# A change to a kernel

A Trainium2 kernel in raw Bass. Each change is traced through the code before it is run; then its result is given, and at the end why.

## The inputs

From the reference program:

~~~python
D_MODEL = 1024
BATCH = 1
SEQ = 512
DEPTH = 2
N_A = DEPTH // 2
N_B = DEPTH - N_A
EPS = 1e-6
D_FF = ((8 * D_MODEL + 3 * 256 - 1) // (3 * 256)) * 256
SSM_EXPAND = 2
D_INNER = SSM_EXPAND * D_MODEL
SSM_HEADDIM = 64
SSM_HEADS = D_INNER // SSM_HEADDIM
SSM_STATE = 128
SSM_GROUPS = 4
SSM_HPG = SSM_HEADS // SSM_GROUPS
CONV_W = 4
SSD_CHUNK = 256
D_XBC = D_INNER + 2 * SSM_GROUPS * SSM_STATE
D_SSM_IN = D_INNER + D_XBC + SSM_HEADS
NSA_HEADS = 16
NSA_KV_HEADS = 4
NSA_GROUP = NSA_HEADS // NSA_KV_HEADS
NSA_HEAD_DIM = 64
CMP_BLOCK = 32
CMP_STRIDE = 16
CMP_HIDDEN = 256
SEL_BLOCK = 64
N_SEL = 16
WINDOW = 512
Q_BLOCK = 128
N_BRANCH = 3
D_NSA_Q = NSA_HEADS * NSA_HEAD_DIM + NSA_HEADS * N_BRANCH
D_KV = 6 * NSA_KV_HEADS * NSA_HEAD_DIM
ROPE_THETA = 500000.0
ROT_DIMS = NSA_HEAD_DIM // 4
DEPTH_2 = 1
CHUNK = 64
GDN_HEADS = 4
GDN_HEAD_DIM = 128
GDN_WIDTH = GDN_HEADS * GDN_HEAD_DIM
GDN_CONV = 4
SB_HEADS = 8
SB_HEAD_DIM = 64
SB_WIDTH = SB_HEADS * SB_HEAD_DIM
def setup_inputs(seed=0):
    out = dict(first_inputs(seed))
    for name, value in second_inputs(seed + 1).items():
        if name != "x":
            out[name + "_2"] = value
    return out
def setup_inputs(seed=0):
    import zlib
    import numpy as np
    out = dict(_drawn_inputs(seed))
    spreads = {}
    factors = {'cmp_pos_k': 6.69,
     'norm_mix_pre_2': 4.022,
     'gdn_norm_w_2': 59.022,
     'norm_mix_post_2': 19.195,
     'norm_ffn_pre_2': 54.252,
     'norm_ffn_post_2': 103.796}
    for name, (base, spread) in spreads.items():
        noise = np.random.default_rng([zlib.crc32(name.encode()), seed]).standard_normal(out[name].shape)
        drawn = base * np.exp(spread * noise) if base else spread * noise
        out[name] = __import__('jax').numpy.asarray(drawn.astype(out[name].dtype))
    for name, factor in factors.items():
        out[name] = (out[name] * factor).astype(out[name].dtype)
    return out
~~~

## The kernel

This version passes the check below. Parts that the changes do not touch are left out, as marked.

~~~python
from contextlib import ExitStack, contextmanager
import numpy as np
import concourse.bass as bass
from concourse import mybir
ALU = mybir.AluOpType
ACT = mybir.ActivationFunctionType
AX = mybir.AxisListType
F32 = mybir.dt.float32
F32R = mybir.dt.float32r
P = 128
T = 512
D = 1024
KC = D // P
TT = T // P
EPS = 1e-6
D_FF, D_INNER, SSM_HEADS, SSM_GROUPS = 2816, 2048, 32, 4
XS_TILES = D_INNER // P
D_FF_2 = 4096
SLOTS = 4
# ... lines 20 to 23 left out
    w_in, w_out, groups = f"ffn_w_in.{layer}", f"ffn_w_out.{layer}", [(0, 8), (8, 8), (16, 6)]
    hidden = [[(w_in, 0, KC, c0 + (g0 + t) * P, P) for t in range(n) for c0 in (0, D_FF)] for g0, n in groups]
    outs = [[(w_out, g0, n, o * P, P) for o in range(KC)] for g0, n in groups]
    return hidden[0] + hidden[1] + outs[0] + hidden[2] + outs[1] + outs[2]
def relu2_units():
    hidden = [[("w_ff1_2.0", 0, KC, (8 * g + t) * P, P) for t in range(8)] for g in range(4)]
    outs = [[("w_ff2_2.0", 8 * g, 8, o * P, P) for o in range(KC)] for g in range(4)]
    return hidden[0] + hidden[1] + outs[0] + hidden[2] + outs[1] + hidden[3] + outs[2] + outs[3]
def unit_list():
    units, at = [], {}
    def part(name, more):
        at[name] = len(units)
        units.extend(more)
    ssm = "ssm_w_in.0"
# ... lines 38 to 63 left out
def column_list():
    cols = [("c", 8), ("mod_b0", 48), ("kv_mod_b", 16), ("mod_b1", 48), ("conv_w", 4 * 24), ("conv_b", 24),
# ... lines 66 to 71 left out
    at = 0
# ... lines 73 to 76 left out
NCOLS = column_list()
# ... lines 78 to 80 left out
NCMP = 31
class Links:
    def __init__(self, eng, sem):
        self.eng, self.sem, self.n, self.more = eng, sem, 0, 0
# ... lines 85 to 93 left out
def loop(eng, count, links, per):
    with eng.Fori(0, count) as i:
        start = links.n if links else 0
        if links:
            links.more = i * per
        yield i
    if links:
        assert links.n - start == per, (links.n - start, per)
        links.n, links.more = start + count * per, 0
def build(nc, dram):
    units, at = unit_list()
    NU = len(units)
    with ExitStack() as ctx:
        def sem(name):
            return ctx.enter_context(nc.semaphore(name))
        def sbuf(name, width, dt=F32, scope=ctx, parts=P):
            return scope.enter_context(nc.sbuf_tensor(name, [parts, width], dt))
        def bank(name):
            return ctx.enter_context(nc.psum_tensor(name, [P, T], F32))
        cols = sbuf("cols", NCOLS)
# ... lines 114 to 116 left out
        w_hi = [sbuf(f"w_hi{i}", D, F32R) for i in range(SLOTS)]
        w_lo = [sbuf(f"w_lo{i}", D, F32R) for i in range(SLOTS)]
# ... lines 119 to 123 left out
        sq = sbuf("sq", 2 * T)
        tn = sbuf("tn", 2 * T)
        rt = sbuf("rt", 8)
        diag = sbuf("diag", T)
        h_hi = sbuf("h_hi", KC * T, F32R)
        h_lo = sbuf("h_lo", KC * T, F32R)
        G = [bank("G0"), bank("G1")]
        NRM = bank("NRM")
        STAT = bank("STAT")
        B4, B5, B6, B7 = bank("B4"), bank("B5"), bank("B6"), bank("B7")
        stat = STAT[:, 0:4]
        modp = B7[:, 0:112]
        def col(name, i=0, parts=P, n=1):
            a = COLS[name][0] + i
            return cols[0:parts, a:a + n]
# ... lines 139 to 142 left out
        ones1 = col("ones")
        loaded, cols_ready = sem("loaded"), sem("cols_ready")
        raw_ready = [sem(f"raw_ready{i}") for i in range(SLOTS)]
        hi_done, lo_done, unit_done = sem("hi_done"), sem("lo_done"), sem("unit_done")
        mod_ready, mod_used, mod_summed, mod_reduced, mod_done = (
            sem("mod_ready"), sem("mod_used"), sem("mod_summed"), sem("mod_reduced"), sem("mod_done"))
        sq_done, sq_used, root_done, diag_done, rb_done = (
            sem("sq_done"), sem("sq_used"), sem("root_done"), sem("diag_done"), sem("rb_done"))
        tn_done, hh_done, hl_done, x_done = sem("tn_done"), sem("hh_done"), sem("hl_done"), sem("x_done")
# ... lines 152 to 163 stand in the diff
        for name, w in (("h_mix0", 8), ("ssm", 16), ("h_ffn0", 8), ("ffn0", 22), ("h_kv", 8), ("h_mix1", 8),
                        ("h_ffn1", 8), ("ffn1", 22), ("h_mix2", 8), ("gdn", 4), ("sc", 4),
                        ("mix2", 8), ("h_ffn2", 8), ("ffn2", 32)):
            splits[name] = k
            k += w
        outputs, k = {}, 0
# ... lines 170 to 175 stand in the diff
        _s = {}
        def S(name):
            if name not in _s:
                _s[name] = sem(name)
            return _s[name]
        def load_unit(sp, i, j, wait=True):
            if wait:
                sp.wait_ge(lo_done, SLOTS * i + j - SLOTS + 1)
            sp.dma_start(raw[j][:, :], dram["units"][bass.ds(i * P * SLOTS + j * P, P), :]).then_inc(raw_ready[j], 16)
        def prep(act, u, i=0):
            s = u % SLOTS
            if u >= NU:
                return
            act.wait_ge(raw_ready[s], i * 16 + 16 * (u // SLOTS + 1))
            if u >= SLOTS:
                act.wait_ge(unit_done, i * SLOTS + u - SLOTS + 1)
            act.activation(w_hi[s][:, :], raw[s][:, :], ACT.Identity).then_inc(hi_done, 1)
        def split(pool, u, i=0):
            s = u % SLOTS
            pool.wait_ge(hi_done, i * SLOTS + u + 1)
            if u >= SLOTS:
                pool.wait_ge(unit_done, i * SLOTS + u - SLOTS + 1)
            pool.tensor_tensor(w_lo[s][:, :], raw[s][:, :], w_hi[s][:, :].bitcast(F32), ALU.subtract).then_inc(lo_done, 1)
        def product(pe, u, hi, lo, i=0, out=None, m=P, blocks=range(KC), src=0, inc=True):
            s = u % SLOTS
            out = G[u % 2] if out is None else out
            pe.wait_ge(lo_done, i * SLOTS + u + 1)
            n = 0
            for k in blocks:
                c = slice((src + n) * T, (src + n + 1) * T)
                for q, (a, b) in enumerate(((w_hi, hi), (w_hi, lo), (w_lo, hi))):
                    ins = pe.matmul(out[0:m, :], a[s][:, k * P:k * P + m], b[:, c],
                                    start=(n == 0 and q == 0), stop=(n == len(blocks) - 1 and q == 2))
# ... lines 209 to 214 stand in the diff
            g = i + g
            act.wait_ge(mod_used, g)
            act.dma_start(mod_w[:, :], dram["modw"][bass.ds(g * P, P), :]).then_inc(mod_ready, 16)
        def mod_first_load(act, g):
            if g >= 3:
                act.wait_ge(mod_used, g - 2)
            act.dma_start(mod_first[g % 3], dram["modw"][g * P:(g + 1) * P, :]).then_inc(mod_first_ready[g % 3], 16)
        def mod_sum(v, link, g, i=0, first=False):
            g = i + g
            src = mod_first[g % 3] if first else mod_w[:, :]
# ... lines 225 to 237 left out
        def mod_reduce(pe, g, i=0):
            g = i + g
            pe.wait_ge(mod_used, g + 1)
            for b in range(2):
                ins = pe.matmul(modp[:, bass.ds(g * 2 + b, 1)] if not isinstance(g, int) else modp[:, 2 * g + b:2 * g + b + 1],
                                mod_acc[:, b * P:(b + 1) * P], ones1, start=True, stop=True)
            ins.then_inc(mod_reduced, 1)
# ... lines 245 to 255 left out
        def stat_square(act, q, src):
            if q >= 2:
                act.wait_ge(sq_used, q - 1)
            act.activation(sq[:, (q % 2) * T:(q % 2 + 1) * T], src, ACT.Square).then_inc(sq_done, 1)
        def stat_sums(pe, n, q0, count):
            if n:
                pe.wait_ge(root_done, n)
            for q in range(q0, q0 + count):
                pe.wait_ge(sq_done, q + 1)
                for c in range(TT):
                    a = (q % 2) * T + c * P
                    ins = pe.matmul(stat[:, c:c + 1], sq[:, a:a + P], ones1, start=(q == q0 and c == 0),
                                    stop=(q == q0 + count - 1), skip_group_check=True)
                ins.then_inc(sq_used, 1)
        def stat_root(act, n, q_end, width):
            act.wait_ge(sq_used, q_end)
            if n:
                act.wait_ge(diag_done, n)
            act.activation(rt[:, 0:4], stat, ACT.Sqrt, bias=col("eps"), scale=1.0 / width).then_inc(root_done, 1)
# ... lines 275 to 287 left out
        def h_vector(v, n, k0, bcol, dst=None, late=None):
            hi, lo = dst or (h_hi, h_lo)
# ... lines 290 to 305 left out
        def h_scalar(act, k0, bcol, free, hi=None):
            hi = hi or h_hi
            for i in range(KC):
                k = k0 + i
                act.wait_ge(tn_done, k + 1)
                act.activation(hi[:, i * T:(i + 1) * T], tn[:, (k % 2) * T:(k % 2 + 1) * T], ACT.Identity,
                               bias=bcol(i)).then_inc(hh_done, 1)
        def modcol(c0):
            return lambda i: mod[:, c0 + i:c0 + i + 1]
        def full_ready(v, k):
            if k >= 2:
                v.wait_ge(hh_done, k - 1)
                v.wait_ge(hl_done, k - 1)
        def part_high(act, k, dst, i):
            act.wait_ge(tn_done, k + 1)
            act.activation(dst[:, i * T:(i + 1) * T], tn[:, (k % 2) * T:(k % 2 + 1) * T], ACT.Identity).then_inc(hh_done, 1)
        def part_low(v, k, dst, i, hi=None):
            hi = u_hi[u_lo.index(dst)] if hi is None else hi
            v.wait_ge(hh_done, k + 1)
            v.tensor_tensor(dst[:, i * T:(i + 1) * T], tn[:, (k % 2) * T:(k % 2 + 1) * T],
                            hi[:, i * T:(i + 1) * T].bitcast(F32), ALU.subtract).then_inc(hl_done, 1)
        def add_output(v, u, count, dst, first, i=0):
            unit_ready(v, u, i)
            if first:
# ... lines 330 to 341 stand in the diff
            gate_times_gain(v, link, name, gate, nth) if gate is not None else link(v.tensor_copy(amul[:, :], col(name, n=8)))
            stat_diag(v, link, n)
            v.wait_ge(rb_done, n + 1)
            for i in range(KC):
                c = slice(i * T, (i + 1) * T)
                link(v.scalar_tensor_tensor(y[:, c], y[:, c], amul[:, i:i + 1], NRM[:, :], ALU.mult, ALU.mult))
                v.tensor_tensor(x[:, c], x[:, c], y[:, c], ALU.add).then_inc(x_done, 1)
        def pre_scalar(act, name, xs, k0, bcol):
            n, q0 = norms[name]
            for i in range(KC):
                act.wait_ge(x_done, xs + i + 1)
# ... lines 353 to 367 left out
        def ffn_tensor(pe, u0, groups, per, k0, y0, mods=None):
            hidden = outs = 0
            for kind, g, n, du in ffn_steps(groups, per):
                u1, m0 = u0 + du, mod_at(mods, hidden, outs)
                if kind == "H":
# ... lines 373 to 390 stand in the diff
                    pe.wait_ge(tn_done, k0 + hidden)
                    pe.wait_ge(sa_done, sa0(k0) + hidden + 1)
                    with loop(pe, 2, None, 0) as i:
                        for j in range(4):
                            pe.wait_ge(yo_done, i * 4 + y0 + outs + j - 1)
# ... lines 396 to 399 left out
        def ffn_scalar(act, u0, groups, per, k0, y0, name, mods=None):
            hidden = outs = 0
            for kind, g, n, du in ffn_steps(groups, per):
                u1, m0 = u0 + du, mod_at(mods, hidden, outs)
                if kind == "H":
                    body = SLOTS // per
                    with loop(act, n // body, None, 0) as i:
                        for j in range(body):
# ... lines 408 to 414 left out
                            act.activation(sq[:, s], G[(u1 + j * per) % 2][:, :],
                                           ACT.Silu if per == 2 else ACT.Relu).then_inc(sa_done, 1)
                            act.wait_ge(tn_done, i * body + k + 1)
                            act.activation(u_hi[g % 2][:, bass.ds(i * (body * T) + j * T, T)], tn[:, s],
# ... lines 419 to 441 stand in the diff
                if kind == "H":
                    body = SLOTS // per
                    with loop(v, n // body, link, 7 * body if mods is not None else 0) as i:
                        for j in range(body):
                            if mods is not None:
                                mod_sum(v, link, m0 + j, i * body)
                            k = k0 + hidden + j
                            s = slice((k % 2) * T, (k % 2 + 1) * T)
                            v.wait_ge(sa_done, i * body + sa0(k0) + hidden + j + 2)
                            v.wait_ge(hl_done, i * body + k - 1)
                            if per == 2:
                                unit_ready(v, u1 + j * per + 1, i)
                                v.tensor_tensor(tn[:, s], sq[:, s], G[(u1 + 1) % 2][:, :], ALU.mult).then_inc(tn_done, 1)
                            else:
                                v.tensor_tensor(tn[:, s], sq[:, s], sq[:, s], ALU.mult).then_inc(tn_done, 1)
                            v.wait_ge(hh_done, i * body + k + 1)
                            d = bass.ds(i * (body * T) + j * T, T)
# ... lines 459 to 464 stand in the diff
                            if mods is not None and g < 2 and j % 2:
                                mod_sum(v, link, m0 + j // 2, i * 2)
                            add_output(v, u1 + j, 0, y[:, bass.ds(i * (4 * T) + j * T, T)], g == 0, i)
                    outs += KC
# ... lines 469 to 476 left out
        mod_first_ready = [mod_ready, sem("mod_ready1"), sem("mod_ready2")]
# ... lines 478 to 485 left out
        hb, gt, cw2 = sbuf("hb", 4, scope=att), sbuf("gt", 4 * 48, scope=att), sbuf("cw2", 256, scope=att)
# ... lines 487 to 499 left out
        att_in, gate_a, gate_mm, gate_done = S("att_in"), S("gate_a"), S("gate_mm"), S("gate_done")
# ... lines 501 to 508 left out
        SB_, TB_, OB_ = [B4, B5], [B6, B7], NRM
        uk, ug, uq, uo = at["kv"], at["gates"], at["q"], at["o"]
        perm, negm = cst("perm"), cst("negmask")
        def rope_vector(v, link, src, turned, dst, fin):
            link(v.tensor_tensor(dst, src, rope[:, 0:T], ALU.mult))
# ... lines 514 to 520 stand in the diff
                    pe.wait_ge(kv_done, t - 5)
                src = sq[:, (t % 2) * T:(t % 2 + 1) * T]
                if t // 2 % 2 == 0:
                    pe.matmul((B4, B5)[t % 2][:, :], perm, src, start=True, stop=True).then_inc(aux_mm, 1)
                else:
# ... lines 526 to 534 stand in the diff
                    pe.wait_ge(kx_done, t - 5)
                product(pe, uk + t, h_hi, h_lo)
                if t >= 5:
                    aux(t - 1)
            pe.wait_ge(hl_done, splits["h_mix1"] + KC)
# ... lines 540 to 542 left out
            for c, t2 in enumerate((t2k, t2v)):
# ... lines 544 to 554 left out
                for hh in range(2):
                    for m in range(16):
                        w = cw1[:, m * 256 + hh * P:m * 256 + (hh + 1) * P]
                        ins = pe.matmul(B7[:, hh:hh + 1], w, col(("pe_k", "pe_v")[c], m), start=(m == 0), stop=(m == 15))
# ... lines 559 to 564 stand in the diff
                        hsrc = hid[:, (2 * c + kc) * 124 + hd * NCMP:(2 * c + kc) * 124 + (hd + 1) * NCMP]
                        w2 = cw2[:, (2 * c + kc) * 64:(2 * c + kc + 1) * 64]
# ... lines 567 to 573 left out
            pe.wait_ge(hid_done, 4)
            for s in range(TT):
# ... lines 576 to 586 stand in the diff
                if t == 4:
                    h_scalar(act, k0, modcol(64), 0, h1_hi)
                unit_ready(act, uk + t)
                g = G[(uk + t) % 2]
                if t < 4:
                    dst = (t2k, t2k, t2v, t2v)[t]
                    for half in range(2):
                        hd = 2 * (t % 2) + half
                        ins = act.activation(dst[0:64, hd * T:(hd + 1) * T], g[half * 64:half * 64 + 64, :], ACT.Identity)
                    ins.then_inc(t2_a, 1)
                else:
                    if t >= 6:
                        act.wait_ge(aux_mm, t - 5)
                        act.wait_ge(kv_done, t - 5)
                    act.activation(sq[:, (t % 2) * T:(t % 2 + 1) * T], g[:, :], ACT.Identity).then_inc(kx_done, 1)
            prep(act, ug + 2)
            unit_ready(act, ug)
            act.wait_ge(hl_done, k0 + KC)
            act.activation(gsig, G[ug % 2][0:48, :], ACT.Sigmoid).then_inc(gate_a, 1)
            for c in range(2):
                act.wait_ge(cmp_mm, c + 1)
                if c == 0:
                    act.dma_start(cw1[:, :], dram["cw1"][P:2 * P, :]).then_inc(w1_ready, 16)
                link(act.activation(hb[:, 0:2], B7[:, 0:2], ACT.Identity))
                for hh in range(2):
                    act.activation(hid[:, (2 * c + hh) * 124:(2 * c + hh + 1) * 124], B6[:, hh * 124:(hh + 1) * 124],
                                   ACT.Silu, bias=hb[:, hh:hh + 1]).then_inc(hid_done, 1)
        def nsa_kv_vector(v, link):
            for t in range(4):
# ... lines 616 to 629 stand in the diff
                    dst = ksel if t < 8 else kwin
                    rope_vector(v, link, sq[:, (t % 2) * T:(t % 2 + 1) * T], (B4, B5)[t % 2][:, :],
                                dst[:, (t % 2) * T:(t % 2 + 1) * T], kv_done)
                else:
                    dst = vsel if t < 8 else vwin
                    v.tensor_copy(dst[:, :].rearrange("p (s c) -> p s c", s=TT)[:, :, (t % 2) * P:(t % 2 + 1) * P],
                                  (B4, B5)[t % 2][:, :].rearrange("p (s c) -> p s c", s=TT)).then_inc(kv_done, 1)
# ... lines 637 to 655 left out
        def nsa_tensor(pe):
# ... lines 657 to 660 left out
            for a in range(NA + 3):
                if a < NA:
# ... lines 663 to 672 left out
                    else:
# ... lines 674 to 677 left out
                        ins = pe.matmul(out[:, qt * P:(qt + 1) * P], ident, negm, start=False, stop=True,
                                        skip_group_check=True)
# ... lines 680 to 721 left out
        def nsa_scalar(act, link):
# ... lines 723 to 728 left out
            for a in range(NA + 3):
                if a < NA:
# ... lines 731 to 736 left out
                    else:
                        w = (qt + 1) * P
                        act.activation(pr[a % 3][:, 0:w], SB_[a % 2][:, 0:w], ACT.Exp, bias=nb[:, a % 4:a % 4 + 1],
                                       scale=0.125, accum_out=sm[:, a % 4:a % 4 + 1]).then_inc(e_done, 1)
                if 2 <= a < NA + 2:
# ... lines 742 to 746 left out
                    src = TB_[b % 2][0:NCMP, :] if kind == "cmp" else TB_[b % 2][:, 0:(qt + 1) * P]
                    dst = ptr[b % 2][0:NCMP, :] if kind == "cmp" else ptr[b % 2][:, 0:(qt + 1) * P]
                    act.activation(dst, src, ACT.Identity).then_inc(pt_done, 1)
                if a % NS == 9 and a // NS < 7:
                    query(a // NS + 1)
                if a % NS == 2 and a > NS:
                    t = a // NS - 1
                    act.wait_ge(pv_mm, NS * (t + 1))
# ... lines 755 to 764 stand in the diff
                v.wait_ge(qp_mm, t + 1)
                rope_vector(v, link, qx[t % 2][:, :], STAT[:, :], qr[t % 2][:, :], qr_done)
            four = lambda ap, n=NCMP: ap.rearrange("p (s c) -> p s c", s=TT)
            turn(0)
            for a in range(NA + 3):
                if a < NA:
                    t, (half, kind, qt) = a // NS, STEPS[a % NS]
                    v.wait_ge(s_mm, a + 1)
                    if kind == "cmp":
                        link(v.tensor_tensor(s1[:, :], SB_[a % 2][:, 0:124], cst("cbias", w=124), ALU.add))
                        link(v.tensor_reduce(cs4[:, 0:4], four(s1[:, :]), AX.X, ALU.max))
                        v.tensor_tensor(four(s1[:, :]), four(s1[:, :]),
                                        cs4[:, 0:4].unsqueeze(2).to_broadcast([P, TT, NCMP]), ALU.subtract).then_inc(m_done2, 1)
# ... lines 778 to 803 left out
                if a % NS == 2 and a > NS:
                    t = a // NS - 1
                    v.wait_ge(oh_done, t + 1)
                    v.tensor_tensor(h_lo[:, t * T:(t + 1) * T], OB_[:, :], h_hi[:, t * T:(t + 1) * T].bitcast(F32),
# ... lines 808 to 813 stand in the diff
        g_kd = [sbuf(f"g_kd{i}", T, scope=blk) for i in range(2)]
        g_vt = [sbuf(f"g_vt{i}", T, scope=blk) for i in range(2)]
# ... lines 816 to 850 left out
        uG, uH, uA = at["gdn"], at["gdn_gate"], at["gdn_ab"]
# ... lines 852 to 858 left out
        def chunk(buf, c):
            return heads(buf[:, :])[:, :, c * P:(c + 1) * P]
# ... lines 861 to 873 stand in the diff
                        pe.wait_ge(gate2, t - 13)
                    product(pe, uG + t, h_hi, h_lo)
                elif t == 16:
# ... lines 877 to 966 left out
            for h in range(4):
                n, q0 = norms[f"gdn_{h}"]
# ... lines 969 to 1279 left out
        def sc_tensor(pe):
            pe.wait_ge(bo_lo, 4)
            k0 = splits["sc"]
# ... lines 1283 to 1288 left out
        def sc_scalar(act):
            k0 = splits["sc"]
# ... lines 1291 to 1299 left out
        def sc_vector(v, link):
            k0 = splits["sc"]
# ... lines 1302 to 1340 left out
        def mix_scalar(act):
            k0 = splits["mix2"]
            for o in range(KC):
                for b in range(3):
# ... lines 1345 to 1349 left out
                    act.activation(mod_w[:, b * T:(b + 1) * T], G[n % 2][:, :], ACT.Sigmoid).then_inc(sg_done, 1)
                prep(act, uM + 5 * o + 5)
                prep(act, uM + 5 * o + 6)
# ... lines 1353 to 1362 stand in the diff
                banks = ((B4, B5, B6), (B7, NRM, STAT))[o % 2]
                k = k0 + o
# ... lines 1365 to 1367 left out
                for b in range(3):
# ... lines 1369 to 1373 left out
                    if b == 1:
                        v.tensor_tensor(s, s, extra, ALU.add).then_inc(mg_done, 1)
                        v.wait_ge(mg_done, o + 1)
                v.tensor_tensor(s, s, extra, ALU.add).then_inc(tn_done, 1)
# ... lines 1378 to 1383 stand in the diff
        dtok = sbuf("dtok", TT * SSM_HEADS, scope=ssm)
        atok = sbuf("atok", TT * SSM_HEADS, scope=ssm)
        nega = sbuf("nega", 2 * KC * T - 7680 - 256, scope=ssm)
# ... lines 1387 to 1399 left out
        def conv(v, link, src, out, name, i0, taps, bias, fin, dyn=None):
# ... lines 1401 to 1409 left out
            for d in range(1, taps):
                ins = v.scalar_tensor_tensor(out[:, d:T], src[:, 0:T - d], w(taps - 1 - d), out[:, d:T],
                                             ALU.mult, ALU.add)
                if d < taps - 1:
# ... lines 1414 to 1428 stand in the diff
            for n, src in enumerate((dts[:, T:2 * T], dts[:, 2 * T:3 * T])):
                for s in range(TT):
                    ins = pe.transpose(B4[:, n * P + s * 32:n * P + s * 32 + 32], src[:, s * P:(s + 1) * P],
# ... lines 1432 to 1434 left out
            for g in range(SSM_GROUPS):
# ... lines 1436 to 1438 left out
                for s, (o, w) in enumerate(SEG):
                    dst = (B5, B6, B4, NRM)[s][:, 0:w]
# ... lines 1441 to 1499 left out
        def ssm_scalar(act, link):
# ... lines 1501 to 1516 left out
            with loop(act, 8, None, 0) as i:
                for j in range(2):
# ... lines 1519 to 1533 left out
                    act.activation(zs[:, j * T:(j + 1) * T], G[(ux + 1) % 2][:, :], ACT.Silu).then_inc(zs_done, 1)
            act.wait_ge(y2_done, XS_TILES + 1)
            for g in range(SSM_GROUPS):
                n, q0 = norms[f"ssm{g}"]
# ... lines 1538 to 1542 left out
                for k in range(4 * g, 4 * g + 4):
                    part_high(act, splits["ssm"] + k, u_hi[k // 8], k % 8)
                if g >= 2:
# ... lines 1546 to 1554 stand in the diff
            v.wait_ge(dt_v, 1)
            v.scalar_tensor_tensor(dts[:, T:2 * T], dts[:, 0:T], -1.0, dts[:, 0:T], ALU.mult, ALU.max).then_inc(dt_v, 1)
# ... lines 1557 to 1559 left out
            v.scalar_tensor_tensor(dts[:, T:2 * T], dts[:, 0:T], 0.0, dts[:, T:2 * T], ALU.max, ALU.add).then_inc(dt_v, 1)
# ... lines 1561 to 1563 left out
            v.tensor_tensor_scan(dts[:, 2 * T:3 * T], const_row_ones, dts[:, 0:T], 0.0, ALU.mult, ALU.add).then_inc(dt_v, 1)
# ... lines 1565 to 1576 left out
            for g in range(SSM_GROUPS):
                for s, (o, w) in enumerate(SEG):
                    v.wait_ge(cb_mm, 4 * g + s + 1)
                    src = (B5, B6, B4, NRM)[s][:, 0:w]
# ... lines 1581 to 1587 left out
            with loop(v, 8, link, 2 * (7 + 3)) as i:
                for j in range(2):
# ... lines 1590 to 1592 left out
                    src = G[ux % 2][:, :]
# ... lines 1594 to 1630 left out
            for g in range(SSM_GROUPS):
                n, q0 = norms[f"ssm{g}"]
# ... lines 1633 to 1638 left out
                for k in range(4 * g, 4 * g + 4):
                    kk = splits["ssm"] + k
                    full_ready(v, kk)
                    v.scalar_tensor_tensor(tn[:, (kk % 2) * T:(kk % 2 + 1) * T], ybuf[:, k * T:(k + 1) * T],
                                           col("ssm_norm", k), NRM[:, :], ALU.mult, ALU.mult).then_inc(tn_done, 1)
                    part_low(v, kk, u_lo[k // 8], k % 8)
                if g == 2:
# ... lines 1646 to 1651 stand in the diff
        def _(sp):
            sp.dma_start(cols[:, :], dram["cols"]).then_inc(cols_ready, 16)
            sp.dma_start(const[:, :], dram["const"]).then_inc(loaded, 16)
            sp.dma_start(x[:, :].rearrange("p (k t) -> p k t", k=KC), dram["x"]).then_inc(loaded, 16)
# ... lines 1656 to 1676 left out
        def _(act):
# ... lines 1678 to 1695 left out
            h_scalar(act, 0, modcol(0), 0)
            ssm_scalar(act, link)
# ... lines 1698 to 1703 stand in the diff
            nsa_scalar(act, link)
            residual_scalar(act, "post_mix1")
# ... lines 1706 to 1719 left out
        def _(v):
# ... lines 1721 to 1734 left out
            mod_bias(v, 8, 16, 26)
            residual_vector(v, link, "post_mix0", 16, 2)
# ... lines 1737 to 1743 stand in the diff
            stat_diag(v, link, norms["pre_mix1"][0])
            h_vector(v, norms["pre_mix1"][0], splits["h_kv"], modcol(48))
            nsa_kv_vector(v, link)
            nsa_vector(v, link)
            residual_vector(v, link, "post_mix1", 80, 3)
# ... lines 1749 to 1755 stand in the diff
            stat_diag(v, link, norms["pre_mix2"][0])
            h_vector(v, norms["pre_mix2"][0], splits["h_mix2"], zero)
# ... lines 1758 to 1760 left out
            mix_vector(v, link)
            residual_vector(v, link, "post_mix2", None, 0)
# ... lines 1763 to 1769 stand in the diff
            pe.sem_inc(y_mm, 1)
            pe.wait_ge(cols_ready, 16)
# ... lines 1772 to 1778 left out
            ssm_tensor(pe)
            residual_tensor(pe, "post_mix0", (tn_done, splits["h_ffn0"]))
# ... lines 1781 to 1787 stand in the diff
            stat_sums(pe, n, q0, KC)
            stat_back(pe, n, (x_done, 2 * KC))
            nsa_kv_tensor(pe)
            nsa_tensor(pe)
            residual_tensor(pe, "post_mix1", (ol_done, 8))
# ... lines 1793 to 1799 stand in the diff
            stat_sums(pe, n, q0, KC)
            stat_back(pe, n, (x_done, 4 * KC))
# ... lines 1802 to 1804 left out
            mix_tensor(pe)
            residual_tensor(pe, "post_mix2", (br_done, 24))
# ... lines 1807 to 1813 stand in the diff
    import concourse.bacc as bacc
    from concourse.bass_utils import run_bass_kernel_spmd
# ... lines 1816 to 1829 left out
    units, at = unit_list()
    packed = np.zeros((len(units), P, KC, P), np.float32)
    for u, (name, k0, nk, c0, n) in enumerate(units):
# ... lines 1833 to 1835 left out
    cols = np.zeros((P, NCOLS), np.float32)
# ... lines 1837 to 1907 left out
    dram = {n: nc.dram_tensor("in_" + n, a.shape, F32, kind="ExternalInput").ap() for n, a in arrays.items()}
    dram["acs"] = nc.dram_tensor("acs", (SSM_HEADS, T), F32, kind="Internal").ap()
# ... lines 1910 to 1913 left out
~~~

## The check

Each version is built for the chip and then run in the instruction-level simulator with its race detector on. The run must end, and the outputs must be finite and agree with the reference within bounds. A version can fail by a data race, a semaphore race, a deadlock, NaN or inf, wrong values, a read of memory that it has not written, or a refusal by the build. The simulator fills memory that was never written with NaN and refuses most reads of bytes that still belong to an earlier tile.

## Change 1, to the kernel above

~~~diff
--- before.py
+++ after.py
@@ -152,12 +152,13 @@
         v_link, a_link = sem("v_link"), sem("a_link")
         out_done = sem("out_done")
         yo_done, sa_done = sem("yo_done"), sem("sa_done")
+        ysq_done, ysum_done, ystat_done = sem("ysq_done"), sem("ysum_done"), sem("ystat_done")
         norms, q = {}, 0
-        for n, (name, w) in enumerate([("pre_mix0", 8), *((f"ssm{g}", 4) for g in range(4)), ("post_mix0", 8),
-                                       ("pre_ffn0", 8), ("post_ffn0", 8), ("pre_mix1", 8), ("post_mix1", 8),
-                                       ("pre_ffn1", 8), ("post_ffn1", 8), ("pre_mix2", 8),
+        for n, (name, w) in enumerate([("pre_mix0", 8), *((f"ssm{g}", 4) for g in range(4)), ("post_mix0", 0),
+                                       ("pre_ffn0", 8), ("post_ffn0", 0), ("pre_mix1", 8), ("post_mix1", 0),
+                                       ("pre_ffn1", 8), ("post_ffn1", 0), ("pre_mix2", 8),
                                        *((f"l2_{h}", 1) for h in range(8)), *((f"gdn_{h}", 1) for h in range(4)),
-                                       ("post_mix2", 8), ("pre_ffn2", 8), ("post_ffn2", 8)]):
+                                       ("post_mix2", 0), ("pre_ffn2", 8), ("post_ffn2", 0)]):
             norms[name] = (n, q)
             q += w
         splits, k = {}, 0
@@ -170,6 +171,8 @@
         for name, w in (("ssm", 16), ("ffn0", 24), ("o", 8), ("ffn1", 24), ("out2", 8), ("ffn2", 32)):
             outputs[name] = k
             k += w
+        posts = {n: i for i, n in enumerate(("post_mix0", "post_ffn0", "post_mix1", "post_ffn1", "post_mix2",
+                                             "post_ffn2"))}
         resid = {"mix0": 0, "ffn0": 8, "mix1": 16, "ffn1": 24, "mix2": 32, "ffn2": 40}
         def sa0(k0):
             return sum(w for name, w in (("ffn0", 22), ("ffn1", 22), ("ffn2", 32)) if splits[name] < k0)
@@ -209,6 +212,18 @@
                 n += 1
             if inc:
                 ins.then_inc(unit_done, 1)
+        def product_pair(pe, u, hi, lo, h0, m=(P, P)):
+            pe.wait_ge(lo_done, u + 2)
+            for k in range(KC):
+                pe.wait_ge(hl_done, h0 + k + 1)
+                c = slice(k * T, (k + 1) * T)
+                for e in range(2):
+                    s = (u + e) % SLOTS
+                    for q, (a, b) in enumerate(((w_hi, hi), (w_hi, lo), (w_lo, hi))):
+                        ins = pe.matmul(G[(u + e) % 2][0:m[e], :], a[s][:, k * P:k * P + m[e]], b[:, c],
+                                        start=(k == 0 and q == 0), stop=(k == KC - 1 and q == 2))
+                    if k == KC - 1:
+                        ins.then_inc(unit_done, 1)
         def unit_ready(eng, u, i=0):
             eng.wait_ge(unit_done, i * SLOTS + u + 1)
         def mod_load(act, g, i=0):
@@ -330,12 +345,34 @@
                 v.tensor_copy(dst, G[u % 2][:, :]).then_inc(yo_done, 1)
             else:
                 v.tensor_tensor(dst, dst, G[u % 2][:, :], ALU.add).then_inc(yo_done, 1)
+        def post_square(act, name, o, y0):
+            p = posts[name]
+            act.wait_ge(yo_done, y0 + o + 1)
+            if o >= 3:
+                act.wait_ge(ysum_done, 6 * p + o - 2)
+            dst = diag[:, :] if o == 0 else sq[:, (o % 2) * T:(o % 2 + 1) * T]
+            act.activation(dst, y[:, o * T:(o + 1) * T], ACT.Square).then_inc(ysq_done, 1)
+        def post_sum(v, name, o):
+            p = posts[name]
+            v.wait_ge(ysq_done, 8 * p + o + 1)
+            if o >= 2:
+                v.wait_ge(ysum_done, 6 * p + o - 1)
+            v.tensor_tensor(diag[:, :], diag[:, :], sq[:, (o % 2) * T:(o % 2 + 1) * T], ALU.add).then_inc(ysum_done, 1)
         def residual_scalar(act, name):
-            n, q0 = norms[name]
-            stat_root(act, n, q0 + KC, D)
+            n = norms[name][0]
+            act.wait_ge(ystat_done, 2 * posts[name] + 2)
+            act.wait_ge(diag_done, n)
+            act.activation(rt[:, 0:4], stat, ACT.Sqrt, bias=col("eps"), scale=1.0 / D).then_inc(root_done, 1)
         def residual_tensor(pe, name, free):
             n, q0 = norms[name]
-            stat_sums(pe, n, q0, KC)
+            p = posts[name]
+            pe.wait_ge(root_done, n)
+            for part, (src, ready, count) in enumerate(((diag[:, :], ysum_done, 6 * p + 6), (sq[:, T:2 * T], ysq_done, 8 * p + 8))):
+                pe.wait_ge(ready, count)
+                for c in range(TT):
+                    ins = pe.matmul(stat[:, c:c + 1], src[:, c * P:(c + 1) * P], ones1, start=(part == 0 and c == 0),
+                                    stop=(part == 1), skip_group_check=True)
+                ins.then_inc(ystat_done, 1)
             stat_back(pe, n, free)
         def residual_vector(v, link, name, gate, nth):
             n, q0 = norms[name]
@@ -373,18 +410,30 @@
                     body = SLOTS // per
                     if outs:
                         pe.wait_ge(yo_done, y0 + outs)
-                    with loop(pe, n // body, None, 0) as i:
-                        for j in range(body):
-                            for e in range(per):
-                                u = u1 + j * per + e
-                                if per == 2:
-                                    pe.wait_ge(sa_done if e == 0 else tn_done,
-                                               i * body + (k0 + hidden + j if e else sa0(k0) + hidden + j + 1))
-                                else:
-                                    pe.wait_ge(sa_done, i * body + sa0(k0) + hidden + j)
-                                product(pe, u, h_hi, h_lo, i)
-                            if mods is not None:
-                                mod_reduce(pe, m0 + j, i * body)
+                    def step(j, i=0, started=0):
+                        for e in range(started, per):
+                            u = u1 + j * per + e
+                            if per == 2:
+                                pe.wait_ge(sa_done if e == 0 else tn_done,
+                                           i * body + (k0 + hidden + j if e else sa0(k0) + hidden + j + 1))
+                            else:
+                                pe.wait_ge(sa_done, i * body + sa0(k0) + hidden + j)
+                            product(pe, u, h_hi, h_lo, i)
+                        if mods is not None:
+                            mod_reduce(pe, m0 + j, i * body)
+                    if g == 0:
+                        product_pair(pe, u1, h_hi, h_lo, k0 - KC)
+                        if per == 2:
+                            step(0, started=2)
+                        for j in range(2 // per, body):
+                            step(j)
+                        with loop(pe, n // body - 1, None, 0) as i:
+                            for j in range(body, 2 * body):
+                                step(j, i)
+                    else:
+                        with loop(pe, n // body, None, 0) as i:
+                            for j in range(body):
+                                step(j, i)
                     hidden += n
                 else:
                     pe.wait_ge(hl_done, k0 + sum(groups[:g + 1]))
@@ -419,23 +468,21 @@
                                            ACT.Identity).then_inc(hh_done, 1)
                     hidden += n
                 else:
-                    last = g == len(groups) - 1
-                    if u1 + KC == NU:
-                        for j in range(2, KC):
-                            prep(act, u1 + j)
+                    if g == len(groups) - 1:
+                        for j in range(KC):
+                            prep(act, u1 + j + 2)
+                            if j >= 2:
+                                post_square(act, name, j - 2, y0 + outs)
+                        for j in range(KC - 2, KC):
+                            post_square(act, name, j, y0 + outs)
                     else:
                         with loop(act, 2, None, 0) as i:
                             for j in range(4):
                                 if mods is not None and g < 2 and j % 2 == 0:
                                     mod_load(act, m0 + j // 2, i * 2)
                                 prep(act, u1 + j + 2, i)
-                    if last:
-                        q0 = norms[name][1]
-                        for o in range(KC):
-                            act.wait_ge(yo_done, y0 + outs + o + 1)
-                            stat_square(act, q0 + o, y[:, o * T:(o + 1) * T])
                     outs += KC
-        def ffn_vector(v, link, u0, groups, per, k0, y0, mods=None):
+        def ffn_vector(v, link, u0, groups, per, k0, y0, name, mods=None):
             hidden = outs = 0
             for kind, g, n, du in ffn_steps(groups, per):
                 u1, m0 = u0 + du, mod_at(mods, hidden, outs)
@@ -459,6 +506,12 @@
                             v.tensor_tensor(u_lo[g % 2][:, d], tn[:, s], u_hi[g % 2][:, d].bitcast(F32),
                                             ALU.subtract).then_inc(hl_done, 1)
                     hidden += n
+                elif g == len(groups) - 1:
+                    for j in range(KC):
+                        add_output(v, u1 + j, 0, y[:, j * T:(j + 1) * T], False)
+                        if j >= 2:
+                            post_sum(v, name, j - 1)
+                    outs += KC
                 else:
                     with loop(v, 2, link, 14 if mods is not None and g < 2 else 0) as i:
                         for j in range(4):
@@ -514,7 +567,6 @@
             link(v.tensor_tensor(diag[:, :], turned, rope[:, T:2 * T], ALU.mult))
             v.tensor_tensor(dst, dst, diag[:, :], ALU.add).then_inc(fin, 1)
         def nsa_kv_tensor(pe):
-            pe.wait_ge(hl_done, splits["h_kv"] + KC)
             def aux(t):
                 pe.wait_ge(kx_done, t - 3)
                 if t >= 6:
@@ -526,9 +578,9 @@
                     for s in range(TT):
                         ins = pe.transpose((B4, B5)[t % 2][:, s * P:(s + 1) * P], src[:, s * P:(s + 1) * P], ident)
                     ins.then_inc(aux_mm, 1)
-            pe.wait_ge(att_in, 48)
-            for t in range(12):
-                if t >= 2 and t < 6:
+            product_pair(pe, uk, h_hi, h_lo, splits["h_kv"])
+            for t in range(2, 12):
+                if t < 6:
                     pe.wait_ge(t2_a, t - 1)
                     pe.wait_ge(t2_v, t - 1)
                 if t >= 6:
@@ -559,6 +611,7 @@
                 ins.then_inc(cmp_mm, 1)
                 pe.wait_ge(hid_done, 2 * c + 2)
                 pe.wait_ge(kv_done, 8)
+                pe.wait_ge(att_in, 32)
                 for hd in range(4):
                     j, half = hd // 2, hd % 2
                     for kc in range(2):
@@ -576,11 +629,11 @@
                 ins = pe.transpose(B6[:, s * 48:(s + 1) * 48], gsig[:, s * P:(s + 1) * P], cst("ident", parts=48, w=48))
             ins.then_inc(gate_mm, 1)
         gsig = tn[0:48, 0:T]
-        def nsa_kv_scalar(act, link):
+        def nsa_load(act):
             for name, dst in (("rope", rope), ("cw2", cw2)):
                 act.dma_start(dst[:, :], dram[name]).then_inc(att_in, 16)
+        def nsa_kv_scalar(act, link):
             act.dma_start(cw1[:, :], dram["cw1"][0:P, :]).then_inc(w1_ready, 16)
-            act.dma_start(hb[:, 2:4], dram["cols"][:, 0:2]).then_inc(att_in, 16)
             k0 = splits["h_mix1"]
             for t in range(12):
                 prep(act, uk + t + 2)
@@ -616,14 +669,13 @@
                 v.wait_ge(t2_a, t + 1)
                 g = G[(uk + t) % 2]
                 dst = (t2k, t2k, t2v, t2v)[t]
-                if t == 0:
-                    v.wait_ge(att_in, 48)
                 for half in range(2):
                     hd = 2 * (t % 2) + half
                     ins = v.tensor_copy(dst[64:128, hd * T:hd * T + T - 1], g[half * 64:half * 64 + 64, 1:T])
                 ins.then_inc(t2_v, 1)
             one_plus_scale(v, link, "pre_mix1", 72, 3)
             h_vector(v, norms["pre_mix1"][0], splits["h_mix1"], modcol(64), (h1_hi, h1_lo))
+            v.wait_ge(att_in, 32)
             for t in range(4, 12):
                 v.wait_ge(aux_mm, t - 3)
                 if t // 2 % 2 == 0:
@@ -755,10 +807,10 @@
                     act.activation(h_hi[:, t * T:(t + 1) * T], OB_[:, :], ACT.Identity).then_inc(oh_done, 1)
             for o in range(KC):
                 prep(act, uo + o + 2)
-            n, q0 = norms["post_mix1"]
-            for o in range(KC):
-                act.wait_ge(yo_done, outputs["o"] + o + 1)
-                stat_square(act, q0 + o, y[:, o * T:(o + 1) * T])
+                if o >= 2:
+                    post_square(act, "post_mix1", o - 2, outputs["o"])
+            for o in range(KC - 2, KC):
+                post_square(act, "post_mix1", o, outputs["o"])
         def nsa_vector(v, link):
             def turn(t):
                 v.wait_ge(qx_done, t + 1)
@@ -808,6 +860,8 @@
                                     ALU.subtract).then_inc(ol_done, 1)
             for o in range(KC):
                 add_output(v, uo + o, 0, y[:, o * T:(o + 1) * T], True)
+                if o >= 2:
+                    post_sum(v, "post_mix1", o - 1)
         blk = ctx.enter_context(ExitStack())
         g_q, g_k = sbuf("g_q", 4 * T, scope=blk), sbuf("g_k", 4 * T, scope=blk)
         g_aq = [sbuf(f"g_aq{i}", T, scope=blk) for i in range(2)]
@@ -861,13 +915,12 @@
         def piece(buf, h, c):
             return buf[:, h * T + c * P:h * T + (c + 1) * P]
         def gdn_tensor(pe):
-            pe.wait_ge(hl_done, splits["h_mix2"] + KC)
-            pe.wait_ge(x_done, resid["ffn1"] + KC)
+            product_pair(pe, uG, h_hi, h_lo, splits["h_mix2"])
             for t in range(19):
                 if t < 12:
                     if t >= 2:
                         pe.wait_ge(gconv, t - 1)
-                    product(pe, uG + t, h_hi, h_lo)
+                        product(pe, uG + t, h_hi, h_lo)
                 elif t < 16:
                     pe.wait_ge(gconv, 12)
                     if t >= 14:
@@ -1353,10 +1406,10 @@
                 part_high(act, k0 + o, u_hi[0], o)
             for o in range(KC):
                 prep(act, uO2 + o + 2)
-            n, q0 = norms["post_mix2"]
-            for o in range(KC):
-                act.wait_ge(yo_done, outputs["out2"] + o + 1)
-                stat_square(act, q0 + o, y[:, o * T:(o + 1) * T])
+                if o >= 2:
+                    post_square(act, "post_mix2", o - 2, outputs["out2"])
+            for o in range(KC - 2, KC):
+                post_square(act, "post_mix2", o, outputs["out2"])
         def mix_vector(v, link):
             k0 = splits["mix2"]
             for o in range(KC):
@@ -1378,6 +1431,8 @@
                 part_low(v, k, u_lo[0], o)
             for o in range(KC):
                 add_output(v, uO2 + o, 0, y[:, o * T:(o + 1) * T], True)
+                if o >= 2:
+                    post_sum(v, "post_mix2", o - 1)
         ssm = ctx.enter_context(ExitStack())
         cbm = sbuf("cbm", SSM_GROUPS * 1280, scope=ssm)
         seg = sbuf("seg", 2 * 1280, scope=ssm)
@@ -1414,15 +1469,15 @@
                     link(ins)
             ins.then_inc(fin, 1)
         def ssm_tensor(pe):
-            pe.wait_ge(hl_done, KC)
-            product(pe, 0, h_hi, h_lo, m=SSM_HEADS)
+            product_pair(pe, 0, h_hi, h_lo, 0, m=(SSM_HEADS, P))
             for t in range(8):
                 u = ub + t
                 if u == 2:
                     pe.wait_ge(dt_v, 1)
                 if u >= 3:
                     pe.wait_ge(conv_done, t - 1)
-                product(pe, u, h_hi, h_lo)
+                if u >= 2:
+                    product(pe, u, h_hi, h_lo)
                 if t in (3, 7):
                     mod_reduce(pe, 8 + t // 4)
             pe.wait_ge(dt_v, 6)
@@ -1546,9 +1601,10 @@
                     prep(act, at["ssm_out"] + 2 * g - 1)
             for o in range(4, 2 * KC):
                 prep(act, at["ssm_out"] + o + 2)
-            for o in range(KC):
-                act.wait_ge(yo_done, KC + o + 1)
-                stat_square(act, norms["post_mix0"][1] + o, y[:, o * T:(o + 1) * T])
+                if o >= KC + 2:
+                    post_square(act, "post_mix0", o - KC - 2, KC)
+            for o in range(KC - 2, KC):
+                post_square(act, "post_mix0", o, KC)
         def ssm_vector(v, link):
             unit_ready(v, 0)
             v.tensor_scalar(dts[:, 0:T], G[0][0:32, :], col("dt_bias", parts=32), None, ALU.add).then_inc(dt_v, 1)
@@ -1646,6 +1702,8 @@
                     output(1)
             for o in range(3, 2 * KC):
                 output(o)
+                if o >= KC + 2:
+                    post_sum(v, "post_mix0", o - KC - 1)
         const_row_ones = cst("onesf", parts=32, w=1).to_broadcast([32, T])
         block = ctx.enter_context(nc.Block())
         @block.sync
@@ -1698,6 +1756,7 @@
             residual_scalar(act, "post_mix0")
             pre_scalar(act, "pre_ffn0", resid["mix0"], splits["h_ffn0"], modcol(24))
             ffn_scalar(act, at["ffn0"], [8, 8, 6], 2, splits["ffn0"], outputs["ffn0"], "post_ffn0", 26)
+            nsa_load(act)
             residual_scalar(act, "post_ffn0")
             pre_scalar(act, "pre_mix1", resid["ffn0"], splits["h_kv"], modcol(48))
             nsa_kv_scalar(act, link)
@@ -1737,7 +1796,7 @@
             one_plus_scale(v, link, "pre_ffn0", 32, 2)
             stat_diag(v, link, norms["pre_ffn0"][0])
             h_vector(v, norms["pre_ffn0"][0], splits["h_ffn0"], modcol(24))
-            ffn_vector(v, link, at["ffn0"], [8, 8, 6], 2, splits["ffn0"], outputs["ffn0"], 26)
+            ffn_vector(v, link, at["ffn0"], [8, 8, 6], 2, splits["ffn0"], outputs["ffn0"], "post_ffn0", 26)
             mod_bias(v, 24, 32, 56)
             residual_vector(v, link, "post_ffn0", 40, 2)
             one_plus_scale(v, link, "kv_norm", 56, 3)
@@ -1749,7 +1808,7 @@
             one_plus_scale(v, link, "pre_ffn1", 96, 3)
             stat_diag(v, link, norms["pre_ffn1"][0])
             h_vector(v, norms["pre_ffn1"][0], splits["h_ffn1"], modcol(88))
-            ffn_vector(v, link, at["ffn1"], [8, 8, 6], 2, splits["ffn1"], outputs["ffn1"])
+            ffn_vector(v, link, at["ffn1"], [8, 8, 6], 2, splits["ffn1"], outputs["ffn1"], "post_ffn1")
             residual_vector(v, link, "post_ffn1", 104, 3)
             zero = lambda i: col("zero", i)
             link(v.tensor_copy(amul[:, :], col("pre_mix2", n=8)))
@@ -1763,7 +1822,7 @@
             link(v.tensor_copy(amul[:, :], col("pre_ffn2", n=8)))
             stat_diag(v, link, norms["pre_ffn2"][0])
             h_vector(v, norms["pre_ffn2"][0], splits["h_ffn2"], zero)
-            ffn_vector(v, link, at["ffn2"], [8, 8, 8, 8], 1, splits["ffn2"], outputs["ffn2"])
+            ffn_vector(v, link, at["ffn2"], [8, 8, 8, 8], 1, splits["ffn2"], outputs["ffn2"], "post_ffn2")
             residual_vector(v, link, "post_ffn2", None, 0)
         @block.tensor
         def _(pe):
@@ -1781,7 +1840,6 @@
             n, q0 = norms["pre_ffn0"]
             stat_sums(pe, n, q0, KC)
             stat_back(pe, n, (x_done, KC))
-            pe.wait_ge(hl_done, splits["ffn0"])
             ffn_tensor(pe, at["ffn0"], [8, 8, 6], 2, splits["ffn0"], outputs["ffn0"], 26)
             residual_tensor(pe, "post_ffn0", (tn_done, splits["h_kv"]))
             n, q0 = norms["pre_mix1"]
@@ -1793,7 +1851,6 @@
             n, q0 = norms["pre_ffn1"]
             stat_sums(pe, n, q0, KC)
             stat_back(pe, n, (x_done, 3 * KC))
-            pe.wait_ge(hl_done, splits["ffn1"])
             ffn_tensor(pe, at["ffn1"], [8, 8, 6], 2, splits["ffn1"], outputs["ffn1"])
             residual_tensor(pe, "post_ffn1", (tn_done, splits["h_mix2"]))
             n, q0 = norms["pre_mix2"]
@@ -1807,7 +1864,6 @@
             n, q0 = norms["pre_ffn2"]
             stat_sums(pe, n, q0, KC)
             stat_back(pe, n, (x_done, 5 * KC))
-            pe.wait_ge(hl_done, splits["ffn2"])
             ffn_tensor(pe, at["ffn2"], [8, 8, 8, 8], 1, splits["ffn2"], outputs["ffn2"])
             residual_tensor(pe, "post_ffn2", (tn_done, splits["ffn2"]))
 def kernel(**inputs):
~~~

### Trace

1. The diff, hunk by hunk.
- Semaphores `ysq_done`, `ysum_done`, `ystat_done`; the six post norms get width 0 in `norms`; `posts` numbers them 0..5.
- `product_pair`: two units, k-interleaved, into both G banks, waiting on `hl_done` per block.
- `post_square` (act: y to diag/sq), `post_sum` (vector: diag += sq), and rewritten `residual_scalar` and `residual_tensor` (PE into STAT).
- `ffn_tensor`: group 0 opens with the pair. `ffn_scalar`/`ffn_vector`: last output group unrolled with squares and sums.
- NSA: pair for kv, `nsa_load` moved earlier, hb[:, 2:4] load dropped, `att_in` waits 48 become 32 and move.
- GDN and SSM: pair for the first two units; `x_done` wait removed in GDN. Mix, NSA and SSM outputs: squares and sums interleaved.
- Main blocks: call order, `name` argument, three `hl_done` waits removed.

2. Norm numbering. Width 0 removes 8 from q per post norm, so later q0 values shrink and parity holds. The post norms no longer touch `sq_done` or `sq_used`. `stat_square` on q waits `sq_used >= q-1` and `stat_sums` waits `sq_done >= q+1`, both over the shortened numbering. n is unchanged, so `root_done` and `diag_done` still count one per norm.

3. Can the square/sum ring overwrite itself? With p=0: o=0 writes diag, o=1 sq[T:2T], o=2 sq[0:T]. o=3 returns to sq[T:2T] and waits `ysum_done >= 1`, which post_sum(1) supplies after reading it. o=7 waits 5, so post_sum(5) has read that half. post_sum(o) waits `ysq_done >= 8p+o+1` and, from o=2, its own preceding sum, `6p+o-1`. Sums run o=1..6, six increments, matching 6p. Square 7 stays in sq[T:2T], which PE reads as `sq[:, T:2 * T]` after `ysq_done >= 8p+8`. Diag holds squares 0 to 6. All eight are summed once.

4. Do the interleavings deadlock? FFN last group: vector at j=2 stops in post_sum(1) until `ysq_done` is 2. Act issues square 1 at j=3, after prep(u1+5), which needs unit u1+1 done. That product waits at most `yo_done >= y0+outs`, already met. At j=7 vector needs square 6, which act issues after its loop on yo 7 and ysum 4; post_sum(4) was at j=5. Square 7 needs yo 8, signalled by add_output(7) before post_sum(6). SSM maps o=10 to square 0 and o=15 to sum 6 with y0=KC, the same pattern. NSA and mix use it directly. No cycle. In ffn2, prep past NU returns.

5. Who last used diag and sq before squares 0, 1 and 2, which have no ring wait? Square 0 waits `yo_done >= y0+o+1`. That comes from a vector add following a finished PE product, and PE issued its earlier `stat_back` and transposes first. The Trainium skill's TensorE page states MATMULs start and complete in program order, so the earlier diag reads are over. Vector's rope reads of diag precede the same add in its strict FIFO. FFN's sq readers are vector multiplies, which precede the add too.

6. Release of these buffers. `residual_scalar` waits `ystat_done >= 2p+2`, after both PE parts. Only then does `root_done` rise, behind which the diagonal is built. Later `stat_square` writes come after that wait on act. PE waits `root_done >= n` before rewriting STAT. The first matmul alone has start; columns 1 to 3 find clear bits and overwrite, and part 1 accumulates, as the PSUM page's rule allows.

7. `product_pair` accumulation. Units u and u+1 go to different banks, so the interleaved starts do not clear each other. Start is at k=0,q=0, stop at k=7,q=2, and `unit_done` rises once per unit in order. `lo_done >= u+2` needs both units prepared: SSM outputs prepare through `ssm_out + 17`, ffn0's last group through u1+9, so two ahead is met. For units 0 and 1 at kernel start the act lines are left out.

8. Removed bank waits. ffn group 0 lost `sa_done >= sa0+1` and `tn_done >= k0`; both refer to work before the first hidden tile. Block k waits `hl_done >= h0+k+1`, h0 = k0-8, the start of that h split. The vector low part follows all earlier vector G reads, and it needs the act high part, which follows earlier act G reads. GDN's `x_done >= 32` is implied: `hl_done` for h_mix2 comes after those x updates on vector. SSM t=0 is unit 1, inside the pair; unit 2 still waits `dt_v`.

9. `ffn_tensor` loop counts. per=2: the pair is j=0, `step(0, started=2)` does only mod_reduce, step(1) follows, then three trips of j=2,3: units u1+4 up to u1+15. The last trip has i=2, j=3, so hidden index 7. per=1: pair, j=2,3, then one trip of j=4..7, eight units. step(2) waits `sa0+2`, the first Relu's release of its bank.

10. `nsa_load`: is the earlier write into rope or cw2 over live bytes? If their storage is shared with ffn0's hidden tiles, act has already waited the last `yo_done` in square 7, so PE has finished reading those tiles. Mod sums precede that on vector. The address layout is left out. Two loads give 32: vector waits 32 before `rope_vector`, PE waits 32 before cw2. hb[:, 2:4] has no printed reader; bias uses hb[:, 0:1] and 1:2.

11. Call sites: all three `ffn_vector` calls pass name before mods. The post norms' new operands are vector adds in SBUF, act Square into SBUF, and fp32 matmuls; each is legal.

12. Weighing: no printed fault remains. The riskiest access is the unguarded square 0 into diag, closed by `act.wait_ge(yo_done, y0 + o + 1)` behind PE's ordered matmuls. Residual doubt lies in the hidden start-up preps and the address layout. The forecast is a pass.

Verdict before the run: it passes the check (chance of passing: 82 in 100).

### Result

The version passed the check. It also gave the right result on a Trainium2 chip.

## Why change 1 passed

A near version deadlocked:

~~~text
DeadlockException: Deadlock detected!
simulate(): machine quiescent with 42 timeline(s) still parked — deadlock:
  core 0 I-10477: parked on SemWait { wait: SyncWait { sync_type: semaphore, id: 114, ant_name: Some("sq_done"), wait_mode: sem_ge_imm, wait_value: Some(27), wait_reg: None }, receive_overhead_ns: 29 }
  core 0 I-159: parked on SemWait { wait: SyncWait { sync_type: semaphore, id: 106, ant_name: Some("hi_done"), wait_mode: sem_ge_reg, wait_value: None, wait_reg: Some("Pool_tmp_155") }, receive_overhead_ns: 8 }
[cut]
~~~

From that version to this one:

~~~diff
--- before.py
+++ after.py
@@ -153,11 +153,11 @@
         out_done = sem("out_done")
         yo_done, sa_done = sem("yo_done"), sem("sa_done")
-        ysq_done, ysum_done = sem("ysq_done"), sem("ysum_done")
+        ysq_done, ysum_done, ystat_done = sem("ysq_done"), sem("ysum_done"), sem("ystat_done")
         norms, q = {}, 0
-        for n, (name, w) in enumerate([("pre_mix0", 8), *((f"ssm{g}", 4) for g in range(4)), ("post_mix0", 2),
-                                       ("pre_ffn0", 8), ("post_ffn0", 2), ("pre_mix1", 8), ("post_mix1", 2),
-                                       ("pre_ffn1", 8), ("post_ffn1", 2), ("pre_mix2", 8),
+        for n, (name, w) in enumerate([("pre_mix0", 8), *((f"ssm{g}", 4) for g in range(4)), ("post_mix0", 0),
+                                       ("pre_ffn0", 8), ("post_ffn0", 0), ("pre_mix1", 8), ("post_mix1", 0),
+                                       ("pre_ffn1", 8), ("post_ffn1", 0), ("pre_mix2", 8),
                                        *((f"l2_{h}", 1) for h in range(8)), *((f"gdn_{h}", 1) for h in range(4)),
-                                       ("post_mix2", 2), ("pre_ffn2", 8), ("post_ffn2", 2)]):
+                                       ("post_mix2", 0), ("pre_ffn2", 8), ("post_ffn2", 0)]):
             norms[name] = (n, q)
             q += w
@@ -360,6 +360,8 @@
             v.tensor_tensor(diag[:, :], diag[:, :], sq[:, (o % 2) * T:(o % 2 + 1) * T], ALU.add).then_inc(ysum_done, 1)
         def residual_scalar(act, name):
-            n, q0 = norms[name]
-            stat_root(act, n, q0 + 2, D)
+            n = norms[name][0]
+            act.wait_ge(ystat_done, 2 * posts[name] + 2)
+            act.wait_ge(diag_done, n)
+            act.activation(rt[:, 0:4], stat, ACT.Sqrt, bias=col("eps"), scale=1.0 / D).then_inc(root_done, 1)
         def residual_tensor(pe, name, free):
             n, q0 = norms[name]
@@ -371,5 +373,5 @@
                     ins = pe.matmul(stat[:, c:c + 1], src[:, c * P:(c + 1) * P], ones1, start=(part == 0 and c == 0),
                                     stop=(part == 1), skip_group_check=True)
-                ins.then_inc(sq_used, 1)
+                ins.then_inc(ystat_done, 1)
             stat_back(pe, n, free)
         def residual_vector(v, link, name, gate, nth):
~~~

The place most easily broken is the square count, which every later norm but the post norms shares. `post_square` signals `ysq_done`, not `sq_done`, so a post norm must take no place in the running `q`. The zero widths in the `norms` list ensure that, and `residual_tensor` signals `ystat_done` instead of `sq_used`.

The near version gave each post norm width 2 and let the tensor engine add 2 to `sq_used`, while nothing added 2 to `sq_done`. There `pre_ffn0` starts at 8 + 16 + 2 = 26, and `stat_sums` waits `sq_done` for 27, the value in the message. Only 24 squares have signalled by then. The scalar engine may issue q = 26 and 27, because `sq_used` stands at 26; q = 28 needs 27. So `sq_done` stops at 26 and each side waits for the other. The parked `hi_done` wait is likely a consequence, since `prep` runs on the blocked scalar queue.

In this version `pre_ffn0` starts at 24 and waits for 25, which its own first square supplies. `residual_scalar` waits `2 * posts[name] + 2` on `ystat_done`, matching two increments per post norm. The rule comes from the code: a wait computed from an index is met only if the increments made add up to its value.

The trace in hindsight. The forecast was right. Step 2 decided it: post norms touch neither `sq_done` nor `sq_used`, and their width is 0, so producers and waits stay in step. Step 6 covers the replacement count, `ystat_done >= 2p+2`. Step 7 left the first preparations at kernel start open, and step 10 left the storage of `rope` and `cw2` open, because those lines are left out; step 8's numbering of SSM units rests on the left-out value of `ub`. The simulator pass finds no race or deadlock there, and the chip run gave the right result.

To carry over. When a reduction moves to its own semaphores but keeps an entry in a table of running counts, check that its width equals the increments it still makes on every semaphore indexed by that count, producer and consumer alike.
